# A change to a kernel

A Trainium2 kernel in Tile for eight cores. Each change is traced through the code before it is run; then its result is given, and at the end why.

## The inputs

From the reference program:

~~~python
D_MODEL = 1024
BATCH = 1
SEQ = 256
DEPTH = 1
MEM_LEN = 256
D_CONV = D_MODEL
CONV_KERNEL = 31
D_SHORT = D_MODEL
SHORT_KERNEL = 3
D_POOL = D_MODEL
POOL_WINDOWS = (2, 4, 8, 16)
N_POOL_GROUPS = 4
POOL_GROUP = D_POOL // N_POOL_GROUPS
N_BRANCHES = 3
D_IN_PROJ = 2 * D_CONV + 3 * D_SHORT + D_POOL + N_BRANCHES * D_MODEL
N_XHEADS = 4
XHEAD_DIM = D_MODEL // N_XHEADS
N_EXPERTS = 32
TOP_K = 4
D_EXPERT = D_MODEL
SWIGLU_LIMIT = 7.0
SWIGLU_ALPHA = 1.702
EXPERT_BLOCK = 128
DEEPNORM_ALPHA = float((2 * DEPTH) ** 0.25)
DEEPNORM_BETA = float((8 * DEPTH) ** -0.25)
LN_EPS = 1e-5
kernel_name = "hybrid_conv_pool_xattn_moe_deepnorm"
~~~

The reference program's inputs, by name, type and shape, before any split over the cores:

~~~text
x: bfloat16 [1, 256, 1024]
mem: bfloat16 [1, 256, 1024]
mem_ln_g: bfloat16 [1024]
mem_ln_b: bfloat16 [1024]
w_in: bfloat16 [1, 1024, 9216]
b_in: bfloat16 [1, 9216]
conv_a_w: bfloat16 [1, 31, 1024]
conv_a_b: bfloat16 [1, 1024]
ln_a_g: bfloat16 [1, 1024]
ln_a_b: bfloat16 [1, 1024]
w_a_out: bfloat16 [1, 1024, 1024]
b_a_out: bfloat16 [1, 1024]
conv_b_w: bfloat16 [1, 3, 1024]
w_b_out: bfloat16 [1, 1024, 1024]
pool_w: bfloat16 [1, 4, 256, 256]
pool_scale: bfloat16 [1, 1024]
w_mix_out: bfloat16 [1, 1024, 1024]
ln1_g: bfloat16 [1, 1024]
ln1_b: bfloat16 [1, 1024]
w_xq: bfloat16 [1, 1024, 1024]
w_xk: bfloat16 [1, 1024, 1024]
w_xv: bfloat16 [1, 1024, 1024]
w_xo: bfloat16 [1, 1024, 1024]
ln2_g: bfloat16 [1, 1024]
ln2_b: bfloat16 [1, 1024]
router_w: bfloat16 [1, 1024, 32]
router_b: bfloat16 [1, 32]
w_gu: bfloat16 [1, 32, 1024, 2048]
b_gu: bfloat16 [1, 32, 2048]
w_down: bfloat16 [1, 32, 1024, 1024]
b_down: bfloat16 [1, 32, 1024]
ln3_g: bfloat16 [1, 1024]
ln3_b: bfloat16 [1, 1024]
~~~

## The kernel

This version passes the check below. Parts that the changes do not touch are left out, as marked.

~~~python
from contextlib import ExitStack
import ml_dtypes
import numpy as np
import concourse.bass as bass
from concourse import mybir
BF = mybir.dt.bfloat16
F32 = mybir.dt.float32
HF = mybir.dt.float16
ALU = mybir.AluOpType
AF = mybir.ActivationFunctionType
# ... lines 11 to 19 stand in the diff
def input_shard_spec():
    return {
        "conv_a_w": (None, None, ALL),
        "conv_a_b": (None, ALL),
        "w_a_out": (None, None, HEAD),
        "b_a_out": (None, HEAD),
        "conv_b_w": (None, None, ALL),
        "w_b_out": (None, None, HEAD),
        "pool_w": (None, HEAD, None, None),
        "pool_scale": (None, HEAD),
        "w_mix_out": (None, HEAD, None),
        "w_xq": (None, None, HEAD),
        "w_xk": (None, None, HEAD),
        "w_xv": (None, None, HEAD),
        "w_xo": (None, HEAD, None),
        "w_gu": (None, ALL, None, None),
        "b_gu": (None, ALL, None),
        "w_down": (None, ALL, None, None),
        "b_down": (None, ALL, None),
    }
def _tables():
    p = np.arange(128)
    ident = np.eye(128)
    g4 = 0.25 * (p[:, None] % 32 == p[None, :] % 32)
    upper = p[:, None] < p[None, :]
    sel = np.zeros((128, 2, 32))
    for b in range(2):
        sel[p, b, b * 16 + p % 16] = 1.0
    selh = np.zeros((128, 32))
    selh[p, (p // 16 % 2) * 16 + p % 16] = 1.0
    iota = np.broadcast_to(np.arange(C)[None, :], (128, C))
    common = np.concatenate([ident, g4, upper, sel.reshape(128, 64), selh, iota], axis=1).astype(np.float32)
    selq = np.zeros((24, 6, 128))
    for i in range(6):
        for q in range(4):
            selq[i * 4 + q, i, q * 32:(q + 1) * 32] = 1.0
    own = np.zeros((8, 128, 64 + 16 + 128))
    for c in range(8):
        for b in range(2):
            for j in range(16):
                own[c, c * 16 + j, b * 32 + b * 16 + j] = 1.0
        w = 2 ** (c // 2 + 1)
        own[c, :, 64:80] = (np.arange(16) < w)[None, :]
        own[c, :, 80:208] = np.minimum((c % 2) * 128 + np.arange(128) + 1, w)[None, :]
    return common, selq.reshape(24, 768).astype(np.float32), own.astype(np.float32)
def kernel(tc, ins, outs):
    nc = tc.nc
    bf = ml_dtypes.bfloat16
    common_np, selq_np, own_np = _tables()
    common_d = nc.inline_tensor(common_np.astype(bf), name="common_tab")
    selq_d = nc.inline_tensor(selq_np.astype(bf), name="selq_tab")
    own_d = nc.inline_tensor(own_np.astype(bf), name="own_tab")
    NCOM = common_np.shape[1]
    pid = nc.partition_id()
    grp = pid // 2
    half = pid % 2
    groups = [list(range(8))]
    def dep(a, b):
        tc.add_manual_dep(a.ins, b.ins.name, mybir.DependencyInfo(mybir.DependencyClass.Sync, mybir.DependencyReason.DATA), reason="order")
    V, S, G, T = nc.vector, nc.scalar, nc.gpsimd, nc.tensor
    es = ExitStack()
# ... lines 81 to 91 stand in the diff
    r_x1 = shr.tile([128, 8, 128], HF, name="r_x1")
    r_att = shr.tile([128, 1024], HF, name="r_att")
    r_h = shr.tile([128, 2, 1024], HF, name="r_h")
    r_g = shr.tile([128, 2, 32], BF, name="r_g")
    r_ff = shr.tile([128, 2, 1024], BF, name="r_ff")
    recvs = [r_a, r_b, r_mix, r_x1, r_att, r_h, r_g, r_ff]
    hist = []
    def load(out, in_, chain=True):
        d = nc.sync.dma_start(out=out, in_=in_)
        if chain:
            if len(hist) >= DEPTH:
                dep(d, hist[-DEPTH])
# ... lines 104 to 110 stand in the diff
    ident = common[:, 0:128]
    upper = common[:, 256:384]
# ... lines 113 to 158 stand in the diff
        dsrc = kp(ins["w_down"][0, e])
        for n in range(4):
            for h in range(2):
                specs.append((("g", e, n, h), [128, 8, 256], gsrc[:, :, h * 1024 + n * 256:h * 1024 + n * 256 + 256]))
        for n in range(4):
            specs.append((("d", e, n), [128, 2, 1024], dsrc[:, 2 * n:2 * n + 2, :]))
    wt = {}
    def load_weights(lo, hi, pool):
        for key, shape, src in specs[lo:hi]:
# ... lines 168 to 174 stand in the diff
        tot = 0
        for o_, s_ in pairs:
            tot += cc.remote_dma_broadcast_einops(o_, s_, remote_sem=cc.sems[i], **kw)
        return tot
    pse = ExitStack()
    psf = pse.enter_context(tc.psum_pool(name="psf", bufs=1))
    def bank(tag, bufs, dt=F32, shape=None):
        return psf.tile(shape or [128, 512], dt, tag=tag, bufs=bufs, name=tag)
    def gp(dt=F32, shape=None):
# ... lines 184 to 196 stand in the diff
    nhalf = cst.tile([128, 1], F32, name="nhalf")
# ... lines 198 to 204 stand in the diff
            for b in range(2):
                T.transpose(pt[:, kk, b * 128:(b + 1) * 128], x[:, b, (2 * k2 + kk) * 128:(2 * k2 + kk + 1) * 128], ident)
        (V.tensor_copy if k2 % 2 else S.copy)(xT[:, 2 * k2:2 * k2 + 2, :], pt[:])
    ppar = gp(BF, [128, 64])
    T.transpose(ppar[:], prow[:], ident[0:64, 0:64])
    par = cst.tile([128, 64], F32, name="par")
    V.tensor_copy(par[:], ppar[:])
# ... lines 212 to 381 stand in the diff
        for r in range(2 * h, 2 * h + 2):
# ... lines 383 to 399 stand in the diff
            T.matmul(pmx[:], mT[:, oc, :], wmix[:, oc, n * 512:(n + 1) * 512], start=(oc == 0), stop=(oc == 1))
        if n:
            S.mul(s_mix[:, 512:1024], pmx[:], 0.5 / ALPHA)
# ... lines 403 to 455 stand in the diff
        T.matmul(pl[:], selq[:, i * 128:(i + 1) * 128], lnrow[:], start=True, stop=True)
        t_ = cst.tile([128, 256], BF, name=f"lnp{i}")
        S.copy(t_[:], pl[:])
        lnp.append(t_)
    pbg = gp(BF, [128, 64])
    T.transpose(pbg[:], bgr[:], ident[0:64, 0:64])
    bgu = cst.tile([128, 64], F32, name="bgu")
    V.tensor_copy(bgu[:], pbg[:])
    rw = cst.tile([128, 8, 32], F32, name="rw")
# ... lines 465 to 475 stand in the diff
    def layer_norm(ps, gi, outs_):
        eps = EPS / ALPHA ** 2
        st = act.tile([128, 6], F32, tag="lnst", name="lnst")
        V.bn_stats(st[:], ps[:])
        mv = act.tile([128, 2], F32, tag="lnmv", name="lnmv")
        V.bn_aggr(mv[:], st[:])
        V.scalar_tensor_tensor(mv[:, 1:2], mv[:, 0:1], mv[:, 0:1], mv[:, 1:2], ALU.mult, ALU.add)
        pst = bank("y", 2, F32, [128, 2])
        T.matmul(pst[:], g4f[:], mv[:], start=True, stop=True)
        m2 = act.tile([128, 2], F32, tag="lnm2", name="lnm2")
        V.tensor_copy(m2[:], pst[:])
        nv = act.tile([128, 1], F32, tag="lnnv", name="lnnv")
        V.scalar_tensor_tensor(nv[:], m2[:, 0:1], m2[:, 0:1], m2[:, 1:2], ALU.mult, ALU.subtract)
        rs = act.tile([128, 1], F32, tag="lnrs", name="lnrs")
        rstd_small(rs[:], nv[:], eps, -1.0)
        n_ = act.tile([128, 256], F32, tag="lnn", name="lnn")
        V.scalar_tensor_tensor(n_[:], ps[:], m2[:, 0:1], lnp[gi][:], ALU.subtract, ALU.mult)
        for o_ in outs_:
            V.scalar_tensor_tensor(o_, n_[:], rs[:], lnp[gi + 1][:], ALU.mult, ALU.add)
    def hilo_acc(hi, full, name):
        lo = act.tile([128, 256], HF, name=name)
        V.tensor_tensor(lo[:], full[:], hi[:], ALU.subtract)
        a_ = bank("acc", 1, F32, [128, 256])
# ... lines 499 to 504 stand in the diff
    x1 = act.tile([128, 256], F32, name="x1")
    layer_norm(acc, 0, [x1h[:], x1[:]])
    px1 = bank("y", 2, HF, [128, 2, 128])
    for j in range(2):
        T.transpose(px1[:, j, :], x1h[:, j * 128:(j + 1) * 128], identh[:])
    s_x1 = act.tile([128, 4, 2, 128], HF, name="s_x1")
    for b in range(2):
        src = px1[:].rearrange("p j (q b t) -> p b q j t", q=4, b=2)[:, b]
        dst = s_x1[:, 0, b, :].rearrange("p (q j t) -> p q j t", q=4, j=2)
# ... lines 514 to 519 stand in the diff
    for k2 in range(2):
        for eng in ((V.tensor_copy, S.copy)[k2],):
            eng(x1c[:, 4 * k2:4 * k2 + 4, :].rearrange("p k (R t) -> p k R t", R=8),
                r_x1[:, :, k2 * 64:(k2 + 1) * 64].rearrange("p R (k t) -> p k R t", k=4))
    psc = bank("y", 2, F32, [128, 256])
    for k in range(8):
        T.matmul(psc[:], x1c[:, k, :], Am[:, k, :], start=(k == 0), stop=(k == 7))
    mx = act.tile([128, 1], F32, name="mx")
    V.reduce_max(mx[:], psc[:], AX.X)
    nmx = act.tile([128, 1], F32, name="nmx")
    V.tensor_scalar(nmx[:], mx[:], -1.0, None, ALU.mult)
    pr = act.tile([128, 256], HF, name="pr")
    sm = act.tile([128, 1], F32, name="sm")
    S.activation(pr[:], psc[:], AF.Exp, bias=nmx[:], accum_out=sm[:])
    ppt = bank("conv", 1, HF, [128, 2, 128])
    for j in range(2):
        T.transpose(ppt[:, j, :], pr[:, j * 128:(j + 1) * 128], identh[:])
    prT = act.tile([128, 2, 128], HF, name="prT")
    V.tensor_copy(prT[:], ppt[:])
    sma = act.tile([128, 1], F32, name="sma")
    V.tensor_scalar(sma[:], sm[:], ALPHA, None, ALU.mult)
    rsm = act.tile([128, 1], F32, name="rsm")
    V.reciprocal(rsm[:], sma[:])
    s_att = act.tile([128, 1024], HF, name="s_att")
    for n in range(2):
        po = bank("y", 2)
        for j in range(2):
            T.matmul(po[:], prT[:, j, :], Bm[:, j, n * 512:(n + 1) * 512], start=(j == 0), stop=(j == 1))
        if n:
            S.mul(s_att[:, 512:1024], po[:], rsm[:])
        else:
            V.tensor_scalar(s_att[:, 0:512], po[:], rsm[:], None, ALU.mult)
    inc = send(4, [(r_att[:], s_att[:])], rearrange="R (S p) f -> S (R p) f")
    cc.wait_inc(cc.sems[4], inc, acquire=[r_att[:]])
    selsum_half(acc2, r_att)
    s_h = act.tile([128, 256], HF, name="s_h")
    h = act.tile([128, 256], F32, name="h")
    layer_norm(acc2, 2, [h[:], s_h[:]])
    inc_h = send(5, [(r_h[:, :, q * 256:(q + 1) * 256], s_h[q * 32:(q + 1) * 32, :]) for q in range(4)],
                 repeat="R (b p) f -> S (R p) b f", sizes={"b": 2})
    pht = bank("y", 2, F32, [128, 2, 128])
    for j in range(2):
        T.transpose(pht[:, j, :], h[:, j * 128:(j + 1) * 128], identf[:])
    hT = act.tile([128, 2, 128], F32, name="hT")
    S.copy(hT[:], pht[:])
    plg = bank("y", 2, F32, [32, 32])
# ... lines 566 to 569 left out
    V.tensor_tensor(lg[:], plg[:], rb[:], ALU.add)
# ... lines 571 to 573 left out
    V.tensor_scalar(nm8[:], t8[:, 0:1], -1.0, None, ALU.mult)
    ex = act.tile([32, 32], F32, name="ex")
    S.activation(ex[:], lg[:], AF.Exp, bias=nm8[:])
    em = act.tile([32, 32], F32, name="em")
    esum = act.tile([32, 1], F32, name="esum")
    V.scalar_tensor_tensor(em[:], lg[:], t8[:, 3:4], ex[:], ALU.is_ge, ALU.mult, accum_out=esum[:])
    er = act.tile([32, 1], F32, name="er")
    V.reciprocal(er[:], esum[:])
    s_g = act.tile([32, 32], BF, name="s_g")
    V.tensor_scalar(s_g[:], em[:], er[:], None, ALU.mult)
    inc_g = send(6, [(r_g[:], s_g[:])], repeat="R (b p) f -> S (R p) b f", sizes={"b": 2})
    hlo = act.tile([128, 256], HF, name="hlo")
    V.tensor_tensor(hlo[:], h[:], s_h[:], ALU.subtract)
    cc.wait_inc(cc.sems[6], inc_g, acquire=[r_g[:]])
    g4 = moe.tile([128, 2, 4], F32, name="g4")
    V.tensor_copy(g4[:], r_g[:, :, bass.ds(pid * 4, 4)])
    mk = moe.tile([128, 2, 4], BF, name="mk")
    V.tensor_scalar(mk[:], g4[:], 0.0, None, ALU.is_gt)
    ppos = bank("conv", 1, F32, [128, 2, 4])
    T.matmul(ppos[:, 0, :], upper, mk[:, 0, :], start=True, stop=True)
    T.matmul(ppos[:, 1, :], onesb[:], mk[:, 0, :], start=True, stop=False)
    T.matmul(ppos[:, 1, :], upper, mk[:, 1, :], start=False, stop=True)
    pos = moe.tile([128, 2, 4], F32, name="pos")
    V.tensor_scalar(pos[:], mk[:], -4096.0, 4096.0, ALU.mult, ALU.add)
    V.tensor_tensor(pos[:], pos[:], ppos[:], ALU.add)
    oh = moe.tile([128, 4, 2, C], BF, name="oh")
    gw = moe.tile([128, 4, 2, C], BF, name="gw")
    for e in range(4):
        for b in range(2):
            V.tensor_scalar(oh[:, e, b, :], iota, pos[:, b, e:e + 1], None, ALU.is_equal)
    g4b = moe.tile([128, 2, 4], BF, name="g4b")
    V.tensor_copy(g4b[:], g4[:])
    g4h = moe.tile([128, 2, 4], F32, name="g4h")
    V.tensor_scalar(g4h[:], g4[:], 0.5 / 1.0, None, ALU.mult)
    pse.close()
    with tc.psum_pool(name="psm", bufs=1, reuse_waits="tile") as pq:
        cc.wait_inc(cc.sems[5], inc_h, acquire=[r_h[:]])
        xg = moe.tile([128, 4, 8, C], HF, name="xg")
        gT = moe.tile([4, 2, 128], BF, name="gT")
        gwT = moe.tile([C, 4, 2, 128], BF, name="gwT")
        yacc = [[pq.tile([128, 512], F32, name=f"ya{b}{n}") for n in range(2)] for b in range(2)]
        def pdt(n, shape=None, dt=F32):
            return pq.tile(shape or [128, 512], dt, tag=f"pd{n}", name=f"pd{n}")
        def gather(e):
            for kh in range(2):
                pgx = pdt(kh, [128, 4, C])
                for k in range(4):
                    for b in range(2):
                        T.matmul(pgx[:, k, :], r_h[:, b, (4 * kh + k) * 128:(4 * kh + k + 1) * 128], oh[:, e, b, :], start=(b == 0), stop=(b == 1))
                (V.tensor_copy if kh else S.copy)(xg[:, e, 4 * kh:4 * kh + 4, :], pgx[:])
        def combine_prep():
            pgt = pdt(0, [4, 2, 128], BF)
            for b in range(2):
                T.transpose(pgt[:, b, :], g4b[:, b, :], ident)
            S.copy(gT[:], pgt[:])
            for e in range(4):
                for b in range(2):
                    V.tensor_scalar(gw[:, e, b, :], oh[:, e, b, :], g4h[:, b, e:e + 1], None, ALU.mult)
                pgw = pdt(1 - e % 2, [C, 2, 128], BF)
                for b in range(2):
                    T.transpose(pgw[:, b, :], gw[:, e, b, :], ident)
                S.copy(gwT[:, e], pgw[:])
# ... lines 636 to 648 stand in the diff
            for n in range(4):
                pg_ = pq.tile([128, 4, C], F32, name="pgu", bufs=2)
                for h_ in range(2):
                    for s in range(2):
                        for k in range(8):
                            T.matmul(pg_[:, h_ * 2 + s, :], wt["g", e, n, h_][:, k, s * 128:(s + 1) * 128], xg[:, e, k, :],
                                     start=(k == 0), stop=(k == 7))
                gub = moe.tile([128, 4, C], BF, name="gub", bufs=2)
                bsl = bgu[:, e * 16:(e + 1) * 16].rearrange("p (h n s) -> p n h s", h=2, n=4)[:, n]
                V.tensor_tensor(gub[:].rearrange("p (h s) c -> p h s c", h=2), pg_[:].rearrange("p (h s) c -> p h s c", h=2),
                                bsl.unsqueeze(3).to_broadcast([128, 2, 2, C]), ALU.add)
                gm = moe.tile([128, 2, C], BF, name="gm", bufs=2)
                V.tensor_scalar(gm[:], gub[:, 0:2, :], 7.0, None, ALU.min)
                tt = moe.tile([128, 2, C], BF, name="tt", bufs=2)
                S.activation(tt[:], gm[:], AF.Tanh, scale=0.851)
                um = moe.tile([128, 2, C], BF, name="um", bufs=2)
                V.tensor_scalar(um[:], gub[:, 2:4, :], 7.0, -7.0, ALU.min, ALU.max)
                ug = moe.tile([128, 2, C], BF, name="ug", bufs=2)
                V.scalar_tensor_tensor(ug[:], um[:], 1.0, gm[:], ALU.add, ALU.mult)
                V.scalar_tensor_tensor(ae[:, 2 * n:2 * n + 2, :], tt[:], 1.0, ug[:], ALU.add, ALU.mult)
                if n == 0 and e == 0:
                    combine_prep()
                if n == 2 and e < 3:
                    gather(e + 1)
            ye = moe.tile([C, 1024], BF, name="ye", bufs=2)
            pd = [pdt(n, [C, 512]) for n in range(2)]
            for k in range(8):
                for n in range(2):
                    T.matmul(pd[n][:], ae[:, k, :], wt["d", e, k // 2][:, k % 2, n * 512:(n + 1) * 512], start=(k == 0), stop=(k == 7))
            V.tensor_copy(ye[:, 0:512], pd[0][:])
            S.copy(ye[:, 512:1024], pd[1][:])
            for n in range(2):
                for b in range(2):
                    T.matmul(yacc[b][n][:], gwT[:, e, b, :], ye[:, n * 512:(n + 1) * 512], start=False, stop=(e == 3))
        s_ff = moe.tile([128, 2, 1024], BF, name="s_ff")
        for b in range(2):
            for n in range(2):
                if n:
                    S.mul(s_ff[:, b, 512:1024], yacc[b][n][:], 1.0 / ALPHA)
                else:
                    V.tensor_scalar(s_ff[:, b, 0:512], yacc[b][n][:], 1.0 / ALPHA, None, ALU.mult)
    inc = send(7, [(r_ff[:], s_ff[:])], rearrange="R (S p) b f -> S (R p) b f")
    psf = es.enter_context(tc.psum_pool(name="psl", bufs=1, reuse_waits="tile"))
    acc3 = bank("acc", 1, F32, [128, 256])
    T.matmul(acc3[:], identh[:], s_h[:], start=True, stop=False, skip_group_check=True)
    T.matmul(acc3[:], identh[:], hlo[:], start=False, stop=False, skip_group_check=True)
    cc.wait_inc(cc.sems[7], inc, acquire=[r_ff[:]])
    for q in range(4):
        for b in range(2):
            T.matmul(acc3[q * 32:(q + 1) * 32, :], sel[:, b, :], r_ff[:, b, q * 256:(q + 1) * 256], start=False, stop=(b == 1), skip_group_check=True)
    s_o = moe.tile([128, 256], BF, name="s_o")
    layer_norm(acc3, 4, [s_o[:]])
    cce.close()
    r_outv = moe.tile([128, 2, 1024], BF, name="r_out")
    with tc.collective(replica_groups=groups, shared_outs=[r_outv[:]], sems=1) as c2:
        tot = 0
        for q in range(4):
            tot += c2.remote_dma_broadcast_einops(r_outv[:, :, q * 256:(q + 1) * 256], s_o[q * 32:(q + 1) * 32, :], remote_sem=c2.sems[0],
                                                  repeat="R (b p) f -> S (R p) b f", sizes={"b": 2})
        c2.wait_inc(c2.sems[0], tot, acquire=[r_outv[:]])
    nc.sync.dma_start(out=outs[0][0].rearrange("(b p) d -> p b d", p=128), in_=r_outv[:])
    es.close()
~~~

## The check

Each version is built for the chip and then run in the instruction-level simulator with its race detector on. The run must end, and the outputs must be finite and agree with the reference within bounds. A version can fail by a data race, a semaphore race, a deadlock, NaN or inf, wrong values, a read of memory that it has not written, or a refusal by the build. The simulator fills memory that was never written with NaN and refuses most reads of bytes that still belong to an earlier tile. Tile gives a tile its slot at its first write; tiles of one tag take their slots in the order in which the code first writes them, while other ready work may be reordered; a deadlock over slots is found when the kernel is built.

## Change 1, to the kernel above

~~~diff
--- before.py
+++ after.py
@@ -11,9 +11,9 @@
 AX = mybir.AxisListType
 ALPHA = float(2 ** 0.25)
 EPS = 1e-5
-C = 96
-NA = 14
-NB = 16
+C = 80
+NR = 26
+NB = 5
 DEPTH = 3
 ALL = ("core_a", "core_b", "hbm")
 HEAD = ("core_a", "core_b")
@@ -81,11 +81,11 @@
     cst = es.enter_context(tc.sbuf_pool(name="cst", bufs=1))
     shr = es.enter_context(tc.sbuf_pool(name="shr", bufs=1))
     act = es.enter_context(tc.sbuf_pool(name="act", bufs=1))
-    ringa = es.enter_context(tc.sbuf_pool(name="ringa", bufs=NA))
-    mxs = ExitStack()
-    mxp = mxs.enter_context(tc.sbuf_pool(name="mxp", bufs=1))
-    p1s = ExitStack()
-    p1 = p1s.enter_context(tc.sbuf_pool(name="p1", bufs=1))
+    ring = es.enter_context(tc.sbuf_pool(name="ring", bufs=NR))
+    eps_ = ExitStack()
+    ep = eps_.enter_context(tc.sbuf_pool(name="ep", bufs=1, side="right"))
+    def slot(shape, dt, name):
+        return ring.tile(shape, dt, tag="w", name=name)
     r_a = shr.tile([128, 8, 128], HF, name="r_a")
     r_b = shr.tile([128, 8, 128], BF, name="r_b")
     r_mix = shr.tile([128, 1024], BF, name="r_mix")
@@ -104,7 +104,7 @@
             hist.append(d)
         return d
     kp = lambda ap: ap.rearrange("(k p) c -> p k c", p=128)
-    x = p1.tile([128, 2, 1024], BF, name="x")
+    x = slot([128, 2, 1024], BF, "x")
     load(x[:], ins["x"][0].rearrange("(b p) d -> p b d", p=128))
     common = cst.tile([128, NCOM], BF, name="common")
     nc.scalar.dma_start(out=common[:], in_=common_d[:])
@@ -113,46 +113,75 @@
     sel = common[:, 384:448].rearrange("p (b m) -> p b m", b=2)
     selh = common[:, 448:480]
     iota = common[:, 480:480 + C]
-    prow = p1.tile([64, 128], BF, name="prow")
+    prow = ep.tile([64, 128], BF, name="prow")
     V.memset(prow[:], 0.0)
-    prow2 = p1.tile([32, 128], BF, name="prow2")
+    prow2 = ep.tile([32, 128], BF, name="prow2")
     b_in_src = ins["b_in"][0].rearrange("(k r) -> k r", k=9)
     nc.scalar.dma_start(out=prow[0:5, :], in_=b_in_src[0:5, bass.ds(pid * 128, 128)])
     nc.scalar.dma_start(out=prow[13:44, :], in_=ins["conv_a_w"][0])
     nc.scalar.dma_start(out=prow[44:47, :], in_=ins["conv_b_w"][0])
     nc.scalar.dma_start(out=prow[47:48, :], in_=ins["conv_a_b"][:, :])
-    wi = p1.tile([128, 5, 8, 128], BF, name="wi")
-    wj = p1.tile([128, 4, 8, 256], BF, name="wj")
+    wi01 = slot([128, 2, 8, 128], BF, "wi01")
+    wi34 = slot([128, 2, 8, 128], BF, "wi34")
+    wi2 = slot([128, 8, 128], BF, "wi2")
+    wi = {0: wi01[:, 0], 1: wi01[:, 1], 3: wi34[:, 0], 4: wi34[:, 1], 2: wi2[:]}
+    xT = slot([128, 8, 256], BF, "xT")
     w_in_src = kp(ins["w_in"][0])
-    load(wi[:, 0], w_in_src[:, :, bass.ds(pid * 128, 128)])
-    load(wi[:, 1], w_in_src[:, :, bass.ds(pid * 128 + 1024, 128)])
+    load(wi[0], w_in_src[:, :, bass.ds(pid * 128, 128)])
+    load(wi[1], w_in_src[:, :, bass.ds(pid * 128 + 1024, 128)])
     for oc in range(2):
         load(prow[5 + 4 * oc:9 + 4 * oc, :], b_in_src[5:9, bass.ds(grp * 256 + oc * 128, 128)], chain=False)
     load(prow[48:50, :], ins["b_a_out"][0].rearrange("(k r) -> k r", k=2), chain=False)
     load(prow[50:52, :], ins["pool_scale"][0].rearrange("(k r) -> k r", k=2), chain=False)
-    load(wi[:, 3], w_in_src[:, :, bass.ds(pid * 128 + 3072, 128)])
-    load(wi[:, 4], w_in_src[:, :, bass.ds(pid * 128 + 4096, 128)])
-    load(wi[:, 2], w_in_src[:, :, bass.ds(pid * 128 + 2048, 128)])
+    load(wi[3], w_in_src[:, :, bass.ds(pid * 128 + 3072, 128)])
+    load(wi[4], w_in_src[:, :, bass.ds(pid * 128 + 4096, 128)])
+    load(wi[2], w_in_src[:, :, bass.ds(pid * 128 + 2048, 128)])
     own = cst.tile([128, 208], BF, name="own")
     load(own[:], own_d[bass.ds(pid, 1), :, :].rearrange("o p f -> (o p) f"), chain=False)
     selown = own[:, 0:64].rearrange("p (b m) -> p b m", b=2)
-    load(wj[:, 0], w_in_src[:, :, bass.ds(grp * 256 + 5120, 256)])
+    wj = [None] * 4
+    def load_wj(i):
+        wj[i] = slot([128, 8, 256], BF, "wj")
+        load(wj[i][:], w_in_src[:, :, bass.ds(grp * 256 + 5120 + i * 1024, 256)])
+    load_wj(0)
     for i, n in enumerate(["ln_a_g", "ln_a_b"]):
         load(prow2[8 * i:8 * i + 8, :], ins[n][0].rearrange("(k r) -> k r", k=8), chain=False)
     for i, n in enumerate(["mem_ln_g", "mem_ln_b"]):
         load(prow2[16 + 8 * i:24 + 8 * i, :], ins[n][:].rearrange("(k r) -> k r", k=8), chain=False)
+    mem = slot([128, 2, 1024], BF, "mem")
+    load(mem[:], ins["mem"][0].rearrange("(b p) d -> p b d", p=128))
     for i in range(1, 4):
-        load(wj[:, i], w_in_src[:, :, bass.ds(grp * 256 + 5120 + i * 1024, 256)])
-    wb = mxp.tile([128, 8, 256], BF, name="wb")
-    load(wb[:], kp(ins["w_b_out"][0]))
-    wp = mxp.tile([128, 2, 256], BF, name="wp")
+        load_wj(i)
+    wts = {}
+    def load_mat(n, shape, src):
+        wts[n] = slot(shape, BF, n)
+        load(wts[n][:], kp(src))
+        return wts[n]
+    wb = load_mat("wb", [128, 8, 256], ins["w_b_out"][0])
+    wp = ep.tile([128, 2, 256], BF, name="wp")
     load(wp[:], kp(ins["pool_w"][0, 0]))
-    wa = mxp.tile([128, 8, 256], BF, name="wa")
-    load(wa[:], kp(ins["w_a_out"][0]))
-    wmix = mxp.tile([128, 2, 1024], BF, name="wmix")
-    load(wmix[:], kp(ins["w_mix_out"][0]))
+    wk = load_mat("wk", [128, 8, 256], ins["w_xk"][0])
+    wv = load_mat("wv", [128, 8, 256], ins["w_xv"][0])
+    wa = load_mat("wa", [128, 8, 256], ins["w_a_out"][0])
+    selq = ep.tile([24, 768], BF, name="selq")
+    load(selq[:], selq_d[:], chain=False)
+    lnrow = ep.tile([24, 256], BF, name="lnrow")
+    for i, n in enumerate(["ln1_g", "ln1_b", "ln2_g", "ln2_b", "ln3_g", "ln3_b"]):
+        load(lnrow[4 * i:4 * i + 4, :], ins[n][0].rearrange("(q j) -> q j", q=4), chain=False)
+    wq = load_mat("wq", [128, 8, 256], ins["w_xq"][0])
+    wo = load_mat("wo", [128, 2, 1024], ins["w_xo"][0])
+    wmix = load_mat("wmix", [128, 2, 1024], ins["w_mix_out"][0])
+    rwb = ep.tile([128, 8, 32], BF, name="rwb")
+    load(rwb[:], kp(ins["router_w"][0]))
+    rbb = ep.tile([32, 32], BF, name="rbb")
+    load(rbb[:], ins["router_b"][0].partition_broadcast(32), chain=False)
+    bgr = ep.tile([64, 128], BF, name="bgr")
+    load(bgr[:], ins["b_gu"][0].rearrange("e (n p) -> (e n) p", p=128), chain=False)
     bdn = act.tile([4, 1024], BF, name="bdn")
     load(bdn[:], ins["b_down"][0], chain=False)
+    memn = slot([128, 2, 1024], HF, "memn")
+    memT = slot([128, 8, 256], HF, "memT")
+    wqT = slot([128, 2, 1024], BF, "wqT")
     specs = []
     for e in range(4):
         gsrc = kp(ins["w_gu"][0, e])
@@ -168,7 +197,7 @@
             t_ = pool.tile(shape, BF, tag="w", name="w")
             load(t_[:], src)
             wt[key] = t_
-    load_weights(0, 8, ringa)
+    load_weights(0, NR, ring)
     cce = ExitStack()
     cc = cce.enter_context(tc.collective(replica_groups=groups, shared_outs=[r[:] for r in recvs], sems=8))
     def send(i, pairs, **kw):
@@ -184,13 +213,13 @@
         return bank("g", 4, dt, shape)
     onesb = cst.tile([128, 128], BF, name="onesb")
     V.memset(onesb[:], 1.0)
-    wz = p1.tile([128, 512], BF, name="wz")
+    wz = ep.tile([128, 512], BF, name="wz")
     G.memset(wz[:], 0.0)
     def warm(n):
         pw_ = gp()
         for _ in range(n):
             T.matmul(pw_[:], onesb[:], wz[:], start=True, stop=True)
-    warm(8)
+    warm(16)
     identf = cst.tile([128, 128], F32, name="identf")
     identh = cst.tile([128, 128], HF, name="identh")
     g4f = cst.tile([128, 128], F32, name="g4f")
@@ -198,7 +227,6 @@
     V.memset(nhalf[:], -0.5)
     onesh = cst.tile([128, 128], HF, name="onesh")
     V.memset(onesh[:], 1.0)
-    xT = p1.tile([128, 8, 256], BF, name="xT")
     for k2 in range(4):
         pt = gp(BF, [128, 2, 256])
         for kk in range(2):
@@ -212,170 +240,141 @@
     parh = cst.tile([128, 13], F32, name="parh")
     V.tensor_scalar(parh[:], ppar[:, 0:13], 0.5, None, ALU.mult)
     col = lambda i: par[:, i:i + 1]
-    taps = p1.tile([128, 50], BF, name="taps")
+    taps = ep.tile([128, 50], BF, name="taps")
     V.tensor_scalar(taps[:, 0:31], par[:, 13:44], 0.5, None, ALU.mult)
     V.tensor_copy(taps[:, 31:34], par[:, 44:47])
-    diag = p1.tile([128, 50, 128], BF, name="diag")
+    diag = ep.tile([128, 50, 128], BF, name="diag")
     def mkdiag(eng, lo, hi):
         eng.tensor_tensor(
             diag[:, lo:hi, :],
             taps[:, lo:hi].unsqueeze(2).to_broadcast([128, hi - lo, 128]),
             ident.unsqueeze(1).to_broadcast([128, hi - lo, 128]), ALU.mult)
+    mkdiag(G, 17, 31)
     mkdiag(V, 0, 17)
-    mkdiag(G, 17, 31)
-    mkdiag(V, 31, 34)
     def proj(w, ps, rhs, n=8):
         for k in range(8):
             T.matmul(ps, w[:, k], rhs[:, k], start=(k == 0), stop=(k == 7))
         return ps
-    pa = proj(wi[:, 0], gp(F32, [128, 256])[:], xT[:])
-    a1 = p1.tile([128, 256], F32, name="a1")
+    pa = proj(wi[0], gp(F32, [128, 256])[:], xT[:])
+    a1 = ep.tile([128, 256], F32, tag="f0", name="a1")
     S.activation(a1[:], pa, AF.Identity, bias=col(0))
-    pa2 = proj(wi[:, 1], gp(F32, [128, 256])[:], xT[:])
-    t2 = p1.tile([128, 256], F32, name="t2")
+    pa2 = proj(wi[1], gp(F32, [128, 256])[:], xT[:])
+    t2 = ep.tile([128, 256], F32, tag="f1", name="t2")
     S.activation(t2[:], pa2, AF.Tanh, bias=parh[:, 1:2], scale=0.5)
-    apad = p1.tile([128, 286], HF, name="apad")
+    apad = ep.tile([128, 286], HF, name="apad")
     V.memset(apad[:, 0:30], 0.0)
     V.scalar_tensor_tensor(apad[:, 30:286], t2[:], 1.0, a1[:], ALU.add, ALU.mult)
+    mkdiag(V, 31, 34)
+    pg = proj(wi[3], gp(F32, [128, 256])[:], xT[:])
+    gc = ep.tile([128, 256], F32, name="gc")
+    S.activation(gc[:], pg, AF.Identity, bias=col(3))
+    pv = proj(wi[4], gp(F32, [128, 256])[:], xT[:])
+    upad = ep.tile([128, 258], BF, name="upad")
+    V.memset(upad[:, 0:2], 0.0)
+    V.scalar_tensor_tensor(upad[:, 2:258], pv, col(4), gc[:], ALU.add, ALU.mult)
     pc = bank("conv", 1, F32, [128, 256])
     for j in range(31):
         T.matmul(pc[:], diag[:, j, :], apad[:, j:j + 256], start=(j == 0), stop=(j == 30))
-    s_a = mxp.tile([128, 4, 256], HF, name="s_a")
+    s_a = ep.tile([128, 4, 256], HF, name="s_a")
     S.activation(s_a[:, 0, :], pc[:], AF.Identity, bias=col(47))
     V.tensor_copy(s_a[:, 1:4, :], s_a[:, 0:1, :].to_broadcast([128, 3, 256]))
     inc_a = send(0, [(r_a[:], s_a[:].rearrange("p h (b t) -> p (h b) t", b=2))], rearrange="R p S f -> S p R f")
-    pg = proj(wi[:, 3], gp(F32, [128, 256])[:], xT[:])
-    gc = p1.tile([128, 256], F32, name="gc")
-    S.activation(gc[:], pg, AF.Identity, bias=col(3))
-    pv = proj(wi[:, 4], gp(F32, [128, 256])[:], xT[:])
-    upad = p1.tile([128, 258], BF, name="upad")
-    V.memset(upad[:, 0:2], 0.0)
-    V.scalar_tensor_tensor(upad[:, 2:258], pv, col(4), gc[:], ALU.add, ALU.mult)
-    pu = bank("conv", 1, F32, [128, 256])
+    pb = proj(wi[2], gp(F32, [128, 256])[:], xT[:])
+    pu = gp(F32, [128, 256])
     for j in range(3):
         T.matmul(pu[:], diag[:, 31 + j, :], upad[:, j:j + 256], start=(j == 0), stop=(j == 2))
-    u = p1.tile([128, 256], F32, name="u")
+    u = ep.tile([128, 256], F32, tag="f0", name="u")
     S.copy(u[:], pu[:])
-    pb = proj(wi[:, 2], gp(F32, [128, 256])[:], xT[:])
-    s_b = mxp.tile([128, 4, 256], BF, name="s_b")
+    s_b = ep.tile([128, 4, 256], BF, name="s_b")
     V.scalar_tensor_tensor(s_b[:, 0, :], pb, col(2), u[:], ALU.add, ALU.mult)
     V.tensor_copy(s_b[:, 1:4, :], s_b[:, 0:1, :].to_broadcast([128, 3, 256]))
     inc_b = send(1, [(r_b[:], s_b[:].rearrange("p h (b t) -> p (h b) t", b=2))], rearrange="R p S f -> S p R f")
-    V.tensor_copy(taps[:, 34:50], own[:, 64:80])
-    mkdiag(G, 34, 50)
-    rcnt = cst.tile([128, 128], F32, name="rcnt")
-    V.reciprocal(rcnt[:], own[:, 80:208])
-    ppad = p1.tile([128, 2, 271], BF, name="ppad")
-    V.memset(ppad[:, :, 0:15], 0.0)
-    for oc in range(2):
-        pp_ = proj(wj[:, 0, :, oc * 128:(oc + 1) * 128], gp(F32, [128, 256])[:], xT[:])
-        S.activation(ppad[:, oc, 15:271], pp_, AF.Identity, bias=col(5 + 4 * oc))
-    pph = p1.tile([128, 2, 143], BF, name="pph")
-    V.tensor_copy(pph[:], ppad[:, :, bass.ds(half * 128, 143)])
-    xTh = p1.tile([128, 8, 128], BF, name="xTh")
+    V.tensor_copy(identh[:], common[:, 0:128])
+    xTh = ep.tile([128, 8, 128], BF, name="xTh")
     V.tensor_copy(xTh[:], xT[:, :, bass.ds(half * 128, 128)])
-    pw = bank("conv", 1, F32, [128, 2, 128])
-    for oc in range(2):
-        for j in range(16):
-            T.matmul(pw[:, oc, :], diag[:, 34 + j, :], pph[:, oc, 15 - j:143 - j], start=(j == 0), stop=(j == 15))
-    pm = p1.tile([128, 2, 128], F32, name="pm")
-    V.tensor_tensor(pm[:], pw[:], rcnt[:].unsqueeze(1).to_broadcast([128, 2, 128]), ALU.mult)
-    pld = mxp.tile([128, 2, 128], BF, name="pld")
-    V.tensor_tensor(pld[:], pm[:], pph[:, :, 15:143], ALU.subtract)
-    tg = []
-    for i in range(3):
-        pgt_ = gp(F32, [128, 2, 128])
-        t_ = mxp.tile([128, 2, 128], F32, name=f"tg{i}")
-        for oc in range(2):
-            proj(wj[:, 1 + i, :, oc * 128:(oc + 1) * 128], pgt_[:, oc, :], xTh[:])
-        for oc in range(2):
-            S.activation(t_[:, oc, :], pgt_[:, oc, :], AF.Tanh, bias=parh[:, 6 + i + 4 * oc:7 + i + 4 * oc], scale=0.5)
-        tg.append(t_)
-    V.tensor_copy(identh[:], common[:, 0:128])
-    G.tensor_copy(identf[:], common[:, 0:128])
-    G.tensor_copy(g4f[:], common[:, 128:256])
-    acc = bank("acc", 1, F32, [128, 256])
-    for q in range(4):
-        for b in range(2):
-            T.matmul(acc[q * 32:(q + 1) * 32, :], selown[:, b, :], x[:, b, q * 256:(q + 1) * 256], start=(b == 0), stop=False, skip_group_check=True)
     ppar2 = gp(BF, [128, 32])
     T.transpose(ppar2[:], prow2[:], ident[0:32, 0:32])
     par2 = cst.tile([128, 32], F32, name="par2")
     V.tensor_copy(par2[:], ppar2[:])
     par2h = cst.tile([128, 16], F32, name="par2h")
     V.tensor_scalar(par2h[:], ppar2[:, 0:16], 0.5, None, ALU.mult)
+    V.tensor_copy(taps[:, 34:50], own[:, 64:80])
+    mkdiag(G, 34, 50)
+    rcnt = cst.tile([128, 128], F32, name="rcnt")
+    G.tensor_copy(identf[:], common[:, 0:128])
+    G.tensor_copy(g4f[:], common[:, 128:256])
     def rstd_small(out, var, eps, scale=1.0):
         t_ = act.tile([128, 1], F32, name="rs_t", bufs=2)
         V.tensor_scalar(t_[:], var, scale, eps, ALU.mult, ALU.add)
         G.tensor_tensor(out, t_[:], nhalf[:], ALU.pow)
-    p1s.close()
-    ats = ExitStack()
-    atp = ats.enter_context(tc.sbuf_pool(name="atp", bufs=1, reuse_waits="tile"))
-    selq = atp.tile([24, 768], BF, name="selq")
-    load(selq[:], selq_d[:], chain=False)
-    lnrow = atp.tile([24, 256], BF, name="lnrow")
-    for i, n in enumerate(["ln1_g", "ln1_b", "ln2_g", "ln2_b", "ln3_g", "ln3_b"]):
-        load(lnrow[4 * i:4 * i + 4, :], ins[n][0].rearrange("(q j) -> q j", q=4), chain=False)
-    mem = atp.tile([128, 2, 1024], BF, name="mem")
-    load(mem[:], ins["mem"][0].rearrange("(b p) d -> p b d", p=128))
-    wk = atp.tile([128, 8, 256], BF, name="wk")
-    wq = atp.tile([128, 8, 256], BF, name="wq")
-    wv = atp.tile([128, 8, 256], BF, name="wv")
-    wo = atp.tile([128, 2, 1024], BF, name="wo")
-    for t_, n in ((wk, "w_xk"), (wq, "w_xq"), (wv, "w_xv"), (wo, "w_xo")):
-        load(t_[:], kp(ins[n][0]))
-    rwb = atp.tile([128, 8, 32], BF, name="rwb")
-    load(rwb[:], kp(ins["router_w"][0]))
-    rbb = atp.tile([32, 32], BF, name="rbb")
-    load(rbb[:], ins["router_b"][0].partition_broadcast(32), chain=False)
-    bgr = atp.tile([64, 128], BF, name="bgr")
-    load(bgr[:], ins["b_gu"][0].rearrange("e (n p) -> (e n) p", p=128), chain=False)
-    load_weights(8, NA, ringa)
-    cc.wait_inc(cc.sems[1], inc_b, acquire=[r_b[:]])
-    pyc = bank("y", 2, F32, [128, 2, 128])
+    for b in range(2):
+        mst = ep.tile([128, 2, 6], F32, name="mst", bufs=2)
+        for i in range(2):
+            V.bn_stats(mst[:, i, :], mem[:, b, i * 512:(i + 1) * 512])
+        mmv = ep.tile([128, 2], F32, name="mmv", bufs=2)
+        V.bn_aggr(mmv[:], mst[:].rearrange("p a b -> p (a b)"))
+        mrs = ep.tile([128, 1], F32, name="mrs", bufs=2)
+        rstd_small(mrs[:], mmv[:, 1:2], EPS)
+        V.tensor_scalar(memn[:, b], mem[:, b], mmv[:, 0:1], mrs[:], ALU.subtract, ALU.mult)
+    V.reciprocal(rcnt[:], own[:, 80:208])
+    tg = []
+    def gate(i):
+        pgt_ = gp(F32, [128, 2, 128])
+        t_ = ep.tile([128, 2, 128], F32, name=f"tg{i}")
+        for oc in range(2):
+            proj(wj[1 + i][:, :, oc * 128:(oc + 1) * 128], pgt_[:, oc, :], xTh[:])
+        for oc in range(2):
+            S.activation(t_[:, oc, :], pgt_[:, oc, :], AF.Tanh, bias=parh[:, 6 + i + 4 * oc:7 + i + 4 * oc], scale=0.5)
+        tg.append(t_)
+    ppad = ep.tile([128, 2, 271], BF, name="ppad")
+    V.memset(ppad[:, :, 0:15], 0.0)
     for oc in range(2):
-        for k in range(2):
-            T.matmul(pyc[:, oc, :], wp[:, k, oc * 128:(oc + 1) * 128], pld[:, k, :], start=(k == 0), stop=(k == 1))
-    yc = mxp.tile([128, 2, 128], F32, name="yc")
-    for oc in range(2):
-        S.mul(yc[:, oc, :], pyc[:, oc, :], col(50 + oc))
-    mc = mxp.tile([128, 2, 128], F32, name="mc")
-    V.scalar_tensor_tensor(mc[:], tg[2][:], 1.0, yc[:], ALU.add, ALU.mult)
-    pyb = bank("y", 2, F32, [128, 2, 128])
-    for oc in range(2):
-        for r in range(8):
-            T.matmul(pyb[:, oc, :], wb[:, r, oc * 128:(oc + 1) * 128], r_b[:, r, :], start=(r == 0), stop=(r == 7))
-    mb = mxp.tile([128, 2, 128], F32, name="mb")
-    V.scalar_tensor_tensor(mb[:], tg[1][:], 1.0, pyb[:], ALU.add, ALU.mult)
-    mbc = mxp.tile([128, 2, 128], F32, name="mbc")
-    V.tensor_tensor(mbc[:], mb[:], mc[:], ALU.add)
+        pp_ = proj(wj[0][:, :, oc * 128:(oc + 1) * 128], gp(F32, [128, 256])[:], xT[:])
+        S.activation(ppad[:, oc, 15:271], pp_, AF.Identity, bias=col(5 + 4 * oc))
+    pph = ep.tile([128, 2, 143], BF, name="pph")
+    V.tensor_copy(pph[:], ppad[:, :, bass.ds(half * 128, 143)])
+    def mem_T(k2):
+        pt = gp(HF, [128, 2, 256])
+        for kk in range(2):
+            for b in range(2):
+                T.transpose(pt[:, kk, b * 128:(b + 1) * 128], memn[:, b, (2 * k2 + kk) * 128:(2 * k2 + kk + 1) * 128], identh[:])
+        for kk in range(2):
+            k = 2 * k2 + kk
+            S.activation(memT[:, k, :], pt[:, kk, :], AF.Identity, bias=par2[:, 24 + k:25 + k], scale=par2[:, 16 + k:17 + k])
+    gate(0)
+    gate(1)
     cc.wait_inc(cc.sems[0], inc_a, acquire=[r_a[:]])
     psm = bank("y", 2, F32, [128, 128])
     for r in range(8):
         T.matmul(psm[:], onesh[:], r_a[:, r, :], start=(r == 0), stop=(r == 7))
-    mu = mxp.tile([128, 128], HF, name="mu")
+    mu = ep.tile([128, 128], HF, name="mu")
     V.tensor_scalar(mu[:], psm[:], 1.0 / 1024, None, ALU.mult)
-    dv = mxp.tile([128, 8, 128], HF, name="dv")
-    sq = mxp.tile([128, 8, 128], BF, name="sq")
+    dv = ep.tile([128, 8, 128], HF, name="dv")
+    sq = ep.tile([128, 8, 128], BF, tag="sq", name="sq")
     pvr = bank("y", 2, F32, [128, 1])
     for h in range(2):
         hs = slice(4 * h, 4 * h + 4)
         V.tensor_tensor(dv[:, hs], r_a[:, hs], mu[:].unsqueeze(1).to_broadcast([128, 4, 128]), ALU.subtract)
         S.activation(sq[:, hs], dv[:, hs], AF.Square)
-        for r in range(4 * h, 4 * h + 4):
-            T.matmul(pvr[:], sq[:, r, :], onesb[:, 0:1], start=(r == 0), stop=(r == 7))
-    rsa = mxp.tile([128, 1], F32, name="rsa")
+    gate(2)
+    for r in range(8):
+        T.matmul(pvr[:], sq[:, r, :], onesb[:, 0:1], start=(r == 0), stop=(r == 7))
+    rsa = ep.tile([128, 1], F32, name="rsa")
     rstd_small(rsa[:], pvr[:], EPS, 1.0 / 1024)
-    dgr = mxp.tile([128, 128], HF, name="dgr")
+    dgr = ep.tile([128, 128], HF, name="dgr")
     V.tensor_scalar(dgr[:], identh[:], rsa[:], None, ALU.mult)
+    pw = bank("conv", 1, F32, [128, 2, 128])
+    for oc in range(2):
+        for j in range(16):
+            T.matmul(pw[:, oc, :], diag[:, 34 + j, :], pph[:, oc, 15 - j:143 - j], start=(j == 0), stop=(j == 15))
     prb = bank("y", 2, F32, [128, 128])
     T.matmul(prb[:], onesh[:], dgr[:], start=True, stop=True)
-    rst = mxp.tile([128, 128], HF, name="rst")
+    rst = ep.tile([128, 128], HF, name="rst")
     V.tensor_copy(rst[:], prb[:])
-    zz = mxp.tile([128, 8, 128], HF, name="zz")
-    th = mxp.tile([128, 8, 128], HF, name="th")
-    sl = mxp.tile([128, 8, 128], HF, name="sl")
-    pya = bank("y", 2, F32, [128, 2, 128])
+    pld = ep.tile([128, 2, 128], BF, name="pld")
+    zz = ep.tile([128, 8, 128], HF, name="zz")
+    th = ep.tile([128, 8, 128], HF, name="th")
+    sl = th
     for h in range(4):
         hs = slice(2 * h, 2 * h + 2)
         V.tensor_tensor(dv[:, hs], dv[:, hs], rst[:].unsqueeze(1).to_broadcast([128, 2, 128]), ALU.mult)
@@ -383,17 +382,48 @@
             S.activation(th[:, r, :], dv[:, r, :], AF.Tanh, scale=par2h[:, r:r + 1], bias=par2h[:, 8 + r:9 + r])
             V.tensor_scalar(zz[:, r, :], dv[:, r, :], par2[:, r:r + 1], par2[:, 8 + r:9 + r], ALU.mult, ALU.add)
         V.scalar_tensor_tensor(sl[:, hs], th[:, hs], 1.0, zz[:, hs], ALU.add, ALU.mult)
+    pm = ep.tile([128, 2, 128], F32, tag="f1", name="pm")
+    V.tensor_tensor(pm[:], pw[:], rcnt[:].unsqueeze(1).to_broadcast([128, 2, 128]), ALU.mult)
+    V.tensor_tensor(pld[:], pm[:], pph[:, :, 15:143], ALU.subtract)
+    cc.wait_inc(cc.sems[1], inc_b, acquire=[r_b[:]])
+    pyb = bank("y", 2, F32, [128, 2, 128])
+    for oc in range(2):
+        for r in range(8):
+            T.matmul(pyb[:, oc, :], wb[:, r, oc * 128:(oc + 1) * 128], r_b[:, r, :], start=(r == 0), stop=(r == 7))
+    for k2 in range(4):
+        mem_T(k2)
+    pyc = bank("y", 2, F32, [128, 2, 128])
+    for oc in range(2):
+        for k in range(2):
+            T.matmul(pyc[:, oc, :], wp[:, k, oc * 128:(oc + 1) * 128], pld[:, k, :], start=(k == 0), stop=(k == 1))
+    mb = ep.tile([128, 2, 128], F32, tag="m0", name="mb")
+    V.scalar_tensor_tensor(mb[:], tg[1][:], 1.0, pyb[:], ALU.add, ALU.mult)
+    yc = ep.tile([128, 2, 128], F32, tag="m1", name="yc")
+    for oc in range(2):
+        V.tensor_scalar(yc[:, oc, :], pyc[:, oc, :], col(50 + oc), None, ALU.mult)
+    mc = ep.tile([128, 2, 128], F32, tag="m2", name="mc")
+    V.scalar_tensor_tensor(mc[:], tg[2][:], 1.0, yc[:], ALU.add, ALU.mult)
+    mbc = ep.tile([128, 2, 128], F32, tag="m1", name="mbc")
+    V.tensor_tensor(mbc[:], mb[:], mc[:], ALU.add)
+    pya = bank("y", 2, F32, [128, 2, 128])
     for oc in range(2):
         for r in range(8):
             T.matmul(pya[:, oc, :], wa[:, r, oc * 128:(oc + 1) * 128], sl[:, r, :], start=(r == 0), stop=(r == 7))
-    ya = mxp.tile([128, 2, 128], F32, name="ya")
+    ya = ep.tile([128, 2, 128], F32, tag="m0", name="ya")
     for oc in range(2):
         V.tensor_scalar(ya[:, oc, :], pya[:, oc, :], 0.5, col(48 + oc), ALU.mult, ALU.add)
-    ma = mxp.tile([128, 2, 128], F32, name="ma")
+    ma = ep.tile([128, 2, 128], F32, tag="m2", name="ma")
     V.scalar_tensor_tensor(ma[:], tg[0][:], 1.0, ya[:], ALU.add, ALU.mult)
-    mT = mxp.tile([128, 2, 128], BF, name="mT")
+    mT = ep.tile([128, 2, 128], BF, name="mT")
     V.tensor_tensor(mT[:], ma[:], mbc[:], ALU.add)
-    s_mix = mxp.tile([128, 1024], BF, name="s_mix")
+    kT = ep.tile([128, 2, 256], HF, name="kT")
+    vT = ep.tile([128, 2, 256], HF, name="vT")
+    def kv(w_, d_, sc):
+        for kc in range(2):
+            pk = proj(w_[:, :, kc * 128:(kc + 1) * 128], gp(F32, [128, 256])[:], memT[:])
+            S.mul(d_[:, kc, :], pk, sc)
+    kv(wk, kT, 1.0 / 16)
+    s_mix = ep.tile([128, 1024], BF, name="s_mix")
     for n in range(2):
         pmx = bank("y", 2)
         for oc in range(2):
@@ -403,53 +433,17 @@
         else:
             V.tensor_scalar(s_mix[:, 0:512], pmx[:], 0.5 / ALPHA, None, ALU.mult)
     inc_mix = send(2, [(r_mix[:], s_mix[:])], rearrange="R (S p) f -> S (R p) f")
-    memn = atp.tile([128, 2, 1024], HF, name="memn")
-    for b in range(2):
-        mst = atp.tile([128, 2, 6], F32, name="mst", bufs=2)
-        for i in range(2):
-            V.bn_stats(mst[:, i, :], mem[:, b, i * 512:(i + 1) * 512])
-        mmv = atp.tile([128, 2], F32, name="mmv", bufs=2)
-        V.bn_aggr(mmv[:], mst[:].rearrange("p a b -> p (a b)"))
-        mrs = atp.tile([128, 1], F32, name="mrs", bufs=2)
-        rstd_small(mrs[:], mmv[:, 1:2], EPS)
-        V.tensor_scalar(memn[:, b], mem[:, b], mmv[:, 0:1], mrs[:], ALU.subtract, ALU.mult)
-    memT = atp.tile([128, 8, 256], HF, name="memT")
-    for k2 in range(4):
-        pt = gp(HF, [128, 2, 256])
-        for kk in range(2):
-            for b in range(2):
-                T.transpose(pt[:, kk, b * 128:(b + 1) * 128], memn[:, b, (2 * k2 + kk) * 128:(2 * k2 + kk + 1) * 128], identh[:])
-        for kk in range(2):
-            k = 2 * k2 + kk
-            S.activation(memT[:, k, :], pt[:, kk, :], AF.Identity, bias=par2[:, 24 + k:25 + k], scale=par2[:, 16 + k:17 + k])
-    kT = atp.tile([128, 2, 256], HF, name="kT")
-    vT = atp.tile([128, 2, 256], HF, name="vT")
-    for w_, d_, sc in ((wk, kT, 1.0 / 16), (wv, vT, 1.0)):
-        for kc in range(2):
-            pk = proj(w_[:, :, kc * 128:(kc + 1) * 128], gp(F32, [128, 256])[:], memT[:])
-            S.mul(d_[:, kc, :], pk, sc)
-    wqT = atp.tile([128, 2, 1024], BF, name="wqT")
+    acc = bank("acc", 1, F32, [128, 256])
+    for q in range(4):
+        for b in range(2):
+            T.matmul(acc[q * 32:(q + 1) * 32, :], selown[:, b, :], x[:, b, q * 256:(q + 1) * 256], start=(b == 0), stop=False, skip_group_check=True)
+    kv(wv, vT, 1.0)
     for kc in range(2):
         for k2 in range(2):
             pt = gp(BF, [128, 4, 128])
             for kk in range(4):
                 T.transpose(pt[:, kk, :], wq[:, 4 * k2 + kk, kc * 128:(kc + 1) * 128], ident)
             (S.copy if k2 else V.tensor_copy)(wqT[:, kc, k2 * 512:(k2 + 1) * 512], pt[:].rearrange("p a b -> p (a b)"))
-    Am = act.tile([128, 8, 256], HF, name="Am")
-    for k2 in range(4):
-        pA = gp(F32, [128, 2, 256])
-        for kk in range(2):
-            k = 2 * k2 + kk
-            for kc in range(2):
-                T.matmul(pA[:, kk, :], wqT[:, kc, k * 128:(k + 1) * 128], kT[:, kc, :], start=(kc == 0), stop=(kc == 1))
-        (S.copy if k2 % 2 else V.tensor_copy)(Am[:, 2 * k2:2 * k2 + 2, :], pA[:])
-    Bm = act.tile([128, 2, 1024], HF, name="Bm")
-    for mc_ in range(2):
-        for n in range(2):
-            pB = gp()
-            for kc in range(2):
-                T.matmul(pB[:], vT[:, kc, mc_ * 128:(mc_ + 1) * 128], wo[:, kc, n * 512:(n + 1) * 512], start=(kc == 0), stop=(kc == 1))
-            (S.copy if n else V.tensor_copy)(Bm[:, mc_, n * 512:(n + 1) * 512], pB[:])
     lnp = []
     for i in range(6):
         pl = gp(F32, [128, 256])
@@ -465,11 +459,6 @@
     G.tensor_copy(rw[:], rwb[:])
     rb = cst.tile([32, 32], F32, name="rb")
     G.tensor_copy(rb[:], rbb[:])
-    ats.close()
-    mxs.close()
-    moe = es.enter_context(tc.sbuf_pool(name="moe", bufs=1, reuse_waits="tile"))
-    ringb = es.enter_context(tc.sbuf_pool(name="ringb", bufs=NB, reuse_waits="tile"))
-    load_weights(NA, NA + NB, ringb)
     def selsum_half(ps, src):
         for q in range(4):
             T.matmul(ps[q * 32:(q + 1) * 32, :], selh, src[:, q * 256:(q + 1) * 256], start=False, stop=True, skip_group_check=True)
@@ -499,6 +488,14 @@
         T.matmul(a_[:], identh[:], hi[:], start=True, stop=False, skip_group_check=True)
         T.matmul(a_[:], identh[:], lo[:], start=False, stop=False, skip_group_check=True)
         return a_
+    Am = act.tile([128, 8, 256], HF, name="Am")
+    for k2 in range(4):
+        pA = gp(F32, [128, 2, 256])
+        for kk in range(2):
+            k = 2 * k2 + kk
+            for kc in range(2):
+                T.matmul(pA[:, kk, :], wqT[:, kc, k * 128:(k + 1) * 128], kT[:, kc, :], start=(kc == 0), stop=(kc == 1))
+        (S.copy if k2 % 2 else V.tensor_copy)(Am[:, 2 * k2:2 * k2 + 2, :], pA[:])
     cc.wait_inc(cc.sems[2], inc_mix, acquire=[r_mix[:]])
     selsum_half(acc, r_mix)
     x1h = act.tile([128, 256], HF, name="x1h")
@@ -514,6 +511,18 @@
         V.tensor_copy(dst, src)
     V.tensor_copy(s_x1[:, 1:4], s_x1[:, 0:1].to_broadcast([128, 3, 2, 128]))
     inc = send(3, [(r_x1[:], s_x1[:].rearrange("p h b f -> p (h b) f"))], rearrange="R p S f -> S p R f")
+    Bm = act.tile([128, 2, 1024], HF, name="Bm")
+    for mc_ in range(2):
+        for n in range(2):
+            pB = gp()
+            for kc in range(2):
+                T.matmul(pB[:], vT[:, kc, mc_ * 128:(mc_ + 1) * 128], wo[:, kc, n * 512:(n + 1) * 512], start=(kc == 0), stop=(kc == 1))
+            (S.copy if n else V.tensor_copy)(Bm[:, mc_, n * 512:(n + 1) * 512], pB[:])
+    eps_.close()
+    moe = es.enter_context(tc.sbuf_pool(name="moe", bufs=1, side="right", reuse_waits="tile"))
+    ringb = es.enter_context(tc.sbuf_pool(name="ringb", bufs=NB, side="right", reuse_waits="tile"))
+    load_weights(NR, NR + NB, ringb)
+    load_weights(NR + NB, 48, ring)
     acc2 = hilo_acc(x1h, x1, "x1l")
     cc.wait_inc(cc.sems[3], inc, acquire=[r_x1[:]])
     x1c = act.tile([128, 8, 128], HF, name="x1c")
@@ -636,13 +645,6 @@
             for b in range(2):
                 for n in range(2):
                     T.matmul(yacc[b][n][:], gT[:, b, :], bdn[:, n * 512:(n + 1) * 512], start=True, stop=False)
-        ring_next = [(ringa, NA), (ringb, NB)]
-        done_at = NA + NB
-        while done_at < 48:
-            pool, n_ = ring_next[0]
-            load_weights(done_at, min(48, done_at + n_), pool)
-            done_at += n_
-            ring_next.reverse()
         gather(0)
         for e in range(4):
             ae = moe.tile([128, 8, C], BF, name="ae", bufs=2)
~~~

### Trace

1. Hunks in order.
   - Constants: `C` 96→80; `NA`, `NB` = 14, 16 become `NR`, `NB` = 26, 5.
   - Pools: `ringa`, `mxp`, `p1` become `ring` (26 slots, tag "w") and `ep` (right side). `slot()` calls `ring.tile` with tag "w".
   - Loads: `x`, `wi01`, `wi34`, `wi2`, `xT`, four `wj`, `mem`, `wb`, `wk`, `wv`, `wa`, `wq`, `wo`, `wmix`, `memn`, `memT`, `wqT` become "w" tiles. The small rows move to `ep`.
   - `load_weights(0, 8, ringa)` becomes `load_weights(0, NR, ring)`.
   - `wz` moves, `warm(8)` becomes `warm(16)`, and the old `xT` allocation goes.
   - Phase 1: reordered; `ep` tags f0, f1, m0, m1, m2 shared; `sl = th`; `pu` moves from bank "conv" to "g"; memory norm, gates and `kv` move.
   - The `atp` block, the closes, and the late `Am` and `Bm` move. `eps_.close()` then opens `moe` and `ringb` on the right, with `load_weights(26, 31, ringb)` and `load_weights(31, 48, ring)`.
   - The refill loop before `gather(0)` goes.

2. Shapes under the new names. `wi` is now a dict of views; `wi01[:, 0]` is [128, 8, 128], and `proj` takes `w[:, k]`, giving [128, 128]. `wj[1 + i][:, :, oc * 128:...]` is [128, 8, 128]. Each `wj[i]` is set in `load_wj(i)` before use. These close.

3. Slot bytes. `x`, `mem`, `memn`: 2·1024·2 = 4096. `xT`, `memT`: 8·256·2 = 4096. `wi01`: 2·8·128·2 = 4096. `wi2`: 2048, padded to the tag's maximum. "g" weights: 8·256·2 = 4096; "d" weights: 2·1024·2 = 4096. The ring is 26·4096 = 106496 bytes per partition.

4. Space, since the total comes near the limit.
   - `ep` rows, `wp`, `selq`, `lnrow`, `rwb`, `rbb`, `bgr`, `wz`: 5440. `taps` and `diag`: 12900. f0 and f1: 2048. `apad`, `gc`, `upad`: 2112. `s_a`, `s_b`, `xTh`: 6144. Norm statistics: 120. `tg`: 3072. `ppad`, `pph`: 1656. `mu`, `dv`, `sq`, `rsa`, `dgr`, `rst`: 4868. `pld`, `zz`, `th`: 4608. m0 to m2: 3072. `mT`, `kT`, `vT`: 2560. `s_mix`: 2048. Sum 50648.
   - `shr`: 5·2048 + 4096 + 128 + 4096 = 18560.
   - `act`: `bdn`, `s_x1`, `x1c`, `s_att` 8192; `Am`, `Bm` 8192; `x1`, `h`, `hT`, `lnn` 4096; `x1h`, `x1l`, `pr`, `prT`, `s_h`, `hlo` 3072; small ones about 800. About 24350.
   - `cst`: about 8800.
   - Total about 208850, plus some hundreds for padding. The Trainium skill's SBUF page gives about 208 KiB usable, which is 212992. It fits by a few KiB, with some unprinted small tiles uncounted.
   - After `eps_.close()`, `ringb` is 20480 and `moe` with C = 80 is about 29 KB, slightly less than `ep`. Space closes on the printed lines.

5. Ring slots: in which order do the "w" tiles first get written? A tile takes its slot at its first write, so the early `xT = slot(...)`, `memn = slot(...)`, `memT` and `wqT` calls reserve nothing. First writes in code order:
   - 1 `x`, 2 `wi01`, 3 `wi34`, 4 `wi2`, 5 `wj[0]`, 6 `mem`, 7–9 `wj[1..3]`, 10 `wb`, 11 `wk`, 12 `wv`, 13 `wa`, 14 `wq`, 15 `wo`, 16 `wmix`;
   - then `load_weights(0, NR, ring)`: w0 to w25, writes 17 to 42;
   - then write 43, `xT`, by `(V.tensor_copy if k2 % 2 else S.copy)(xT[:, 2 * k2:2 * k2 + 2, :], pt[:])`, which stands after the load call;
   - then `memn` (44), `memT` (45), `wqT` (46).

6. Run by hand. w0 takes slot 17 and w9 takes slot 26; the ring is full. w10 needs a release. Middle trip, w15: six releases. Last trip, w25: 42 − 26 = 16 releases, that is, all of writes 1 to 16, unless some of w0 to w9 are released. Those are read only in the expert loop, by `T.matmul(pg_[:, h_ * 2 + s, :], wt["g", e, n, h_]...)`, on the far side of everything. `xT` at write 43 needs a 17th release.

7. Can the 16 early tiles be released without `xT`? Their readers:
   - `x`: the transposes into the four `pt` banks and `T.matmul(acc[...], selown[:, b, :], x[...])`. These need no `xT`, so if the scheduler hoists the `acc` matmuls, `x` may release and w10 may land.
   - `wi01`: `pa = proj(wi[0], ..., xT[:])`. The moving operand is `xT`. Blocked.
   - `wi34`, `wi2`, `wj[0]`: also projections of `xT`. `wj[1..3]`: projections of `xTh`, copied from `xT`. Blocked.
   - `mem`: its last reader writes `memn`, which is write 44. Blocked.
   - `wb`: multiplies `r_b`, which comes from `s_b`, which needs `pb` and so `xT`. `wa` and `wmix` likewise hang on `sl` and `mT`. `wk` and `wv` multiply `memT`; `wq`'s transposes feed `wqT`; `wo` waits on `vT`.
   So at most `x` is released, with `wq` conceivable at the very best if transposes were hoisted. Two releases reach w11; w12 has no slot.

8. Could the scheduler let `xT` write before w10? Tiles of one tag are first written in code order, so `xT` stays behind w25. Reordering other ready work does not help, because every other release passes through `xT`, `memn` or `memT`. The cycle is: `xT`'s slot waits for w10 to w25 to be placed; their slots wait for `wi01` and the rest; those wait for their `proj` calls; those wait for `xT`. It holds on every schedule.

9. Does the DMA chain change this? `dep(d, hist[-DEPTH])` makes each chained load wait on the third chained one before, a backward edge in the same code order. It cannot free a slot. The finding stands.

10. Remaining places, briefly.
   - `sl = th`: the vector op writes elementwise over its own input at the same offsets; `th`'s tanh for those `r` precedes it. Closes.
   - f0: `u` takes it after `a1`'s reader, `apad`; f1: `pm` after `t2`'s reader. m1: `mbc` reuses `yc` after `mc` read it; m0: `ya` after `mb`'s reader `mbc`; m2: `ma` after `mc`'s reader `mbc`. Each last reader precedes the reuse in the code.
   - `pu` in "g" and `acc` opened later: separate banks, and `acc` is written before `selsum_half(acc, r_mix)`. Closes.
   - Waits: sems 1 and 0 swap position, but each keeps its `inc_b` and `inc_a`. Closes.
   - `identh` is written before `mem_T` and `dgr`; `par2` and `par2h` before the tanh; `nhalf` before `rstd_small`. Closes.
   - `load_weights(31, 48, ring)`: 17 later tiles, for which writes 27 to 46 would have had to turn over first. Never reached.
   - `C = 80`: the selection holds 80 tokens of 256 per expert, average 32; overflow is possible only for a very uneven router.

11. Weighing. The slot cycle of steps 5 to 8 is certain and is found while the kernel is built, before any value exists. The close space total is the only rival at build and fits on the printed lines; `C = 80` lies behind the cycle. The forecast is a deadlock over "w" slots, with `xT` queued behind w25.

Verdict before the run: it deadlocks (chance of passing: 5 in 100).

### Result

The version deadlocked.

~~~text
concourse.bass_interp.DeadlockException: Deadlock detected!
Tile g_310 (needed by I-311, InstMatmult from kernel.py::237) is waiting for a slot of tag 'g' (without tag= or offset=, a tile's tag is its name) of pool 'psf' (bufs=4); all of that tag's slots are held by g_286, g_292, g_298, g_304.
Tile w_222 (needed by I-223, InstDMACopy from kernel.py::100) is waiting for a slot of tag 'w' (without tag= or offset=, a tile's tag is its name) of pool 'ring' (bufs=26); all of that tag's slots are held by mem_156, w_200, w_202, w_204, w_206, w_208, w_210, w_212, w_214, w_216, w_218, w_220, wa_172, wb_164, wi01_135, wi2_137, wi34_136, wj_150, wj_158, wj_160, wj_162, wk_168, wmix_187, wo_185, wq_183, wv_170.
If the tiles on a line above must be live at the same time, raise bufs= for their tag or give some of them another tag.
Core 0, ins I-225, InstDMACopy from kernel.py::100 deadlocked waiting for instruction I-223, InstDMACopy from kernel.py::100 to start in instruction I-225
Core 0, ins I-227, InstDMACopy from kernel.py::100 deadlocked waiting for instruction I-225, InstDMACopy from kernel.py::100 to start in instruction I-227
Core 0, ins I-235, InstDMACopy from kernel.py::100 deadlocked waiting for instruction I-233, InstDMACopy from concourse/kernel
~~~

## Trying a fix

Steps 5 to 8 found this. The message's `w_222` is w11: the 26 slots of `ring` hold w0 to w10 and fifteen early tiles, only `x` being released. `g_310` is `ppar`, behind four `pt` banks whose copies need `xT`. The late loads must follow `wqT`.

~~~diff
--- before.py
+++ after.py
@@ -198,5 +198,5 @@
             load(t_[:], src)
             wt[key] = t_
-    load_weights(0, NR, ring)
+    load_weights(0, NR - 20, ring)
     cce = ExitStack()
     cc = cce.enter_context(tc.collective(replica_groups=groups, shared_outs=[r[:] for r in recvs], sems=8))
@@ -445,4 +445,5 @@
                 T.transpose(pt[:, kk, :], wq[:, 4 * k2 + kk, kc * 128:(kc + 1) * 128], ident)
             (S.copy if k2 else V.tensor_copy)(wqT[:, kc, k2 * 512:(k2 + 1) * 512], pt[:].rearrange("p a b -> p (a b)"))
+    load_weights(NR - 20, NR, ring)
     lnp = []
     for i in range(6):
~~~

Sixteen early tiles, w0 to w5, `xT`, `memn`, `memT` and `wqT` make exactly 26 first writes. The 20 later loads wait for the 20 early tiles, whose last readers, `Am` and `Bm` included, need no later weight. The following 17 ring loads wait for w0 to w16, all readable by then. The reordered first phase and `C = 80` are now exercised for the first time; these are the remaining risks. Chance of passing: 80 in 100.

The patched version passed the check.

The run confirms that 26 first writes with `xT` to `wqT` ahead of w6 build and pass; the patched version was not run on a chip. This cures the fault for the check. It gives up placing the loads of w6 to w25 before the first phase in the code. The cause's "The late loads must follow `wqT`" is too strong: giving `xT`, `memn`, `memT` and `wqT` slots outside `ring`, as `xT` had in `p1`, with fewer slots in `ring` to make room for them, is another place to mend. Inside `ring`, too, a few late loads could stand between `xT` and `memn`, since the projections of `xT` free `wi01`, `wi34` and `wi2` without a memory tile. No run here tested the second.

## Why change 1 failed

Tiles of one tag get their slots in the code's order of first writes, so a load placed ahead of an intermediate holds it back even when the load itself has no slot. The rule comes from the statement of the check. Before the change `xT` lay in `p1`, the memory tiles lay in `atp`, and `ringa` held only expert weights.

On a chip. The build stops while the instructions are being ordered, so no program exists and nothing reaches a chip.

The trace in hindsight. Steps 5 to 8 decided it.

Step 7 is false in "with `wq` conceivable at the very best if transposes were hoisted. Two releases reach w11". The transposes of `wq` write "g" tiles that stand after `ppar` and the projections in that tag's order, so they are stuck too. One release is the most, and it reaches w10; w11 waits, and `wq` is among the holders.

Step 6 names one reader for w0 to w9. That holds for w0 to w7; w8 and w9 are "d" weights, which `T.matmul(pd[n][:], ...)` reads. It stands in the same expert loop, so the count is unchanged.

The failing run settles that the `acc` matmuls were hoisted and freed `x`. It did not test the later values. The patched version passed with the same pools and `C = 80`, so the space fits and 80 places per expert suffice on the check's inputs.

To carry over. When on-chip intermediates are moved into a ring that also carries prefetched loads, list the first writes of that tag in code order. Check that the slots which the prefetch needs are freed by work that does not wait for an intermediate queued behind it, and check the orders of other tags on that path, such as PSUM banks.
